# A change to a kernel

A Trainium2 kernel in raw Bass. Each change is traced through the code before it is run; then its result is given, and at the end why.

## The inputs

From the reference program:

~~~python
D_MODEL = 1024
BATCH = 1
SEQ = 256
DEPTH = 2
POOL_WINDOWS = (2, 4, 8, 16)
N_POOL_GROUPS = len(POOL_WINDOWS)
POOL_WIDTH = D_MODEL // 2
POOL_GROUP = POOL_WIDTH // N_POOL_GROUPS
POOL_OUT_GROUP = D_MODEL // N_POOL_GROUPS
ATTN_HEADS = 8
HEAD_DIM = 64
ATTN_WIDTH = ATTN_HEADS * HEAD_DIM
MOBA_BLOCK = 256
MOBA_TOPK = 3
Q_CHUNK = 16
N_BRANCHES = 2
IN_WIDTH = POOL_WIDTH + 3 * ATTN_WIDTH + N_BRANCHES * D_MODEL
PEER_HEADS = 8
PEER_NKEYS = 128
PEER_EXPERTS = PEER_NKEYS * PEER_NKEYS
PEER_QDIM = 256
PEER_HALF = PEER_QDIM // 2
PEER_TOPK = 16
TOKEN_CHUNK = 128
EPS = 1e-6
kernel_name = "hybrid_pool_moba_peer_trunk"
_drawn_inputs = setup_inputs
def setup_inputs(seed: int = 0) -> dict:
    key = jax.random.key(seed)
    ks = jax.random.split(key, 14)
    f = jnp.float32
    nrm = lambda k_, shape, s: jax.random.normal(k_, shape, f) * s
    return {
        "x": nrm(ks[0], (BATCH, SEQ, D_MODEL), 1.0),
        "mix_norm": 1.0 + nrm(ks[1], (DEPTH, D_MODEL), 0.02),
        "w_in": nrm(ks[2], (DEPTH, D_MODEL, IN_WIDTH), D_MODEL ** -0.5),
        "w_pool": nrm(ks[3], (DEPTH, N_POOL_GROUPS, POOL_GROUP, POOL_OUT_GROUP), POOL_GROUP ** -0.5),
        "pool_scale": 1.0 + nrm(ks[4], (DEPTH, D_MODEL), 0.02),
        "w_attn_up": nrm(ks[5], (DEPTH, ATTN_WIDTH, D_MODEL), ATTN_WIDTH ** -0.5),
        "w_out": nrm(ks[6], (DEPTH, D_MODEL, D_MODEL), D_MODEL ** -0.5),
        "ffn_norm": 1.0 + nrm(ks[7], (DEPTH, D_MODEL), 0.02),
        "peer_wq": nrm(ks[8], (DEPTH, D_MODEL, PEER_HEADS * PEER_QDIM), D_MODEL ** -0.5),
        "peer_keys": nrm(ks[9], (DEPTH, 2, PEER_NKEYS, PEER_HALF), PEER_HALF ** -0.5),
        "peer_u": nrm(ks[10], (DEPTH, PEER_EXPERTS, D_MODEL), D_MODEL ** -0.5),
        "peer_v": nrm(ks[11], (DEPTH, PEER_EXPERTS, D_MODEL), PEER_HEADS ** -0.5),
        "final_norm": 1.0 + nrm(ks[12], (D_MODEL,), 0.02),
    }
def setup_inputs(seed=0):
    import zlib
    import numpy as np
    out = dict(_drawn_inputs(seed))
    spreads = {}
    factors = {}
    for name, (base, spread) in spreads.items():
        noise = np.random.default_rng([zlib.crc32(name.encode()), seed]).standard_normal(out[name].shape)
        drawn = base * np.exp(spread * noise) if base else spread * noise
        out[name] = __import__('jax').numpy.asarray(drawn.astype(out[name].dtype))
    for name, factor in factors.items():
        out[name] = (out[name] * factor).astype(out[name].dtype)
    return out
~~~

## The kernel

This version passes the check below. Parts that the changes do not touch are left out, as marked.

~~~python
from contextlib import ExitStack
from math import ceil
import numpy as np
import concourse.bass as bass
from concourse import mybir
F32 = mybir.dt.float32
U32 = mybir.dt.uint32
ALU = mybir.AluOpType
ACT = mybir.ActivationFunctionType
AX = mybir.AxisListType
P = 128
S = 256
NT = S // P
D = 1024
KC = D // P
HEADS, DH = 8, 64
WINDOWS = (2, 4, 8, 16)
NG = len(WINDOWS)
GOUT = D // NG
AW = HEADS * DH
NA = AW // P
PH, NK, TOPK = 8, 128, 16
NHP = 2 * PH
HK = PH * TOPK
EXPERTS = NK * NK
EPS = 1e-6
LOWEST = -3.0e38
MASKED = -1.0e30
BANK = 512
GELU_C = (2.0 / np.pi) ** 0.5
MIX_START = 3
CHUNK_TICKS = (5, 6, 7, 8, 9, 10, 12, 13, 14, 15, 17, 18, 20, 21, 23, 24, 25, 26, 31, 32.5, 34, 35.5,
               42, 45, 48, 51, 54, 57, 60, 63)
EASY = range(29, 46)
CW = 256
CHUNK = KC * CW
UPW = 512
C_Q, C_K, C_V, C_P, C_GATE = 0, 2, 4, 6, 8
C_UP = C_GATE + 8
C_OUT = C_UP + 2
C_PQ = C_OUT + 4
CHUNKS = C_PQ + 8
W_SLOTS = 2
HELD = 12
HELD_CHUNKS = range(C_UP, C_UP + HELD)
SLOT_CHUNKS = [c for c in range(CHUNKS) if c not in HELD_CHUNKS]
EARLY = C_UP
HEAD_PAIRS = [(hd, hd + 2) for hd in range(HEADS) if hd % 4 < 2]
HEAD_ORDER = [hd for heads in HEAD_PAIRS for hd in heads]
RING = 7
TICKS = HK // 2
DIAGS = 3
COLS = 16
NEVER = 1 << 30
DMA_SCRATCH = 2048
OUTS = 4
REACH = max(WINDOWS)
C_ID = 0
C_IOTA = C_ID + P
C_DIST = C_IOTA + TOPK
C_SHORT = C_DIST + S
C_END = C_SHORT + NG * REACH
G_FFN, G_POOL, G_FINAL = 0, KC, 2 * KC
G_ROWS = 3 * KC
KEYS = 2 * NK
SIDE = KEYS + 2 * KC
def constants():
    c = np.zeros((P, C_END), np.float32)
    c[:, C_ID:C_ID + P] = np.eye(P, dtype=np.float32)
    c[:, C_IOTA:C_IOTA + TOPK] = np.arange(TOPK)
    q, k = np.arange(P)[:, None] + (NT - 1) * P, np.arange(S)[None, :]
    c[:, C_DIST:C_SHORT] = np.where(k <= q, k - q, MASKED)
    for g, w in enumerate(WINDOWS):
        c[:, C_SHORT + g * REACH:C_SHORT + (g + 1) * REACH] = w / np.minimum(np.arange(REACH) + 1, w)
    return c
def weight_chunks(w_in, w_attn_up, w_out, peer_wq):
    depth = w_in.shape[0]
    def cut(w, width):
        k = w.shape[1] // P
        return w.reshape(depth, k, P, -1, width).transpose(0, 3, 2, 1, 4).reshape(depth, -1, P, k * width)
    w_in = np.concatenate([w_in[:, :, AW:4 * AW], w_in[:, :, :AW], w_in[:, :, 4 * AW:]], axis=2)
    return np.concatenate([cut(w_in, CW), cut(w_attn_up, UPW), cut(w_out, CW), cut(peer_wq, CW)], axis=1)
def sides(mix_norm, ffn_norm, peer_keys):
    depth = mix_norm.shape[0]
    gains = np.stack([mix_norm, ffn_norm], axis=1).reshape(depth, 2 * KC, P).transpose(0, 2, 1)
    return np.concatenate([peer_keys.transpose(0, 3, 1, 2).reshape(depth, P, KEYS), gains], axis=2)
def gain_rows(ffn_norm, pool_scale, final_norm):
    depth = ffn_norm.shape[0]
    rows = np.stack([ffn_norm, pool_scale, np.broadcast_to(final_norm, ffn_norm.shape)], axis=1)
    return rows.reshape(depth, G_ROWS, P)
def build(nc, consts, chunks, uv, x, side, rows, w_pool, pool_scale, out):
    depth = side.shape[0]
    windows = depth * NT
    with ExitStack() as ctx:
        def sb(name, shape, dt=F32):
            return ctx.enter_context(nc.sbuf_tensor(name, shape, dt))
        def sem(name):
            return ctx.enter_context(nc.semaphore(name))
# ... lines 99 to 119 left out
        stat = sb("stat", [P, 2, 3])
        warm = sb("warm", [P, 3])
# ... lines 122 to 130 left out
        cabf = sb("cabf", [P, 2, TOPK])
        picked = sb("picked", [P, 2, TOPK])
        cmax = sb("cmax", [P, 1])
        gsum = sb("gsum", [P, 1])
        prob = sb("prob", [P, HK])
        expert = sb("expert", [P, HK], U32)
        last_halves = sb("last_halves", [P, 2, 2], U32)
        buf1 = sb("buf1", [P, 2 * D])
        gates = buf1[:, :]
        pqT = score = buf1[:, :].rearrange("p (a n) -> p a n", a=NHP)
        buf2 = sb("buf2", [P, HEADS * S])
        soft = softT = buf2[:, :].rearrange("p (h n) -> p h n", h=HEADS)
        later_kT = soft[:, HEAD_PAIRS[-1][0]:HEAD_PAIRS[-1][1] + 1:2, :]
# ... lines 144 to 147 left out
        ring = sb("ring", [P, RING, 2 * D])
# ... lines 149 to 153 left out
        wgt = sb("wgt", [P, COLS])
        diag = sb("diag", [P, DIAGS, P])
        gelu_bias = sb("gelu_bias", [P, 1])
        banks = [ctx.enter_context(nc.psum_tensor(f"bank{i}", [P, BANK], F32)) for i in range(6)]
        ybank = [ctx.enter_context(nc.psum_tensor(f"ybank{i}", [P, BANK], F32)) for i in range(2)]
        row_landed = [sem(f"row_landed{i}") for i in range(RING)]
        last_v_landed = [sem(f"last_v_landed{r}") for r in range(2)]
        held_landed = [sem(f"held_landed{i}") for i in range(HELD)]
        w_landed = [sem(f"w_landed{i}") for i in range(W_SLOTS)]
        early_landed = [sem(f"early_landed{i}") for i in range(1, RING)]
        x_in = [sem(f"x_in{t}") for t in range(NT)]
        ident_in = sem("ident_in")
        tables_in = sem("tables_in")
# ... lines 167 to 174 left out
        ssq_done = sem("ssq_done")
        rinv_done = sem("rinv_done")
        root_done = sem("root_done")
# ... lines 178 to 194 left out
        wgt_done = sem("wgt_done")
        diag_done = sem("diag_done")
        dve_summed = sem("dve_summed")
        pe_summed = sem("pe_summed")
        x_final = sem("x_final")
        gained = sem("gained")
        normed_a, normed_v = sem("normed_a"), sem("normed_v")
        bias_set = sem("bias_set")
        def x_of(tile):
            return xs[:, tile * D:(tile + 1) * D]
        def normed(t):
            return buf2[:, t * D:(t + 1) * D]
        def blocks(b):
            return b[:, :].rearrange("p (k n) -> p k n", n=P)
        def when(w, tick):
            return TICKS * (w - 1) + MIX_START + tick
# ... lines 211 to 215 left out
        def query_tick(w, h):
            return when(w, CHUNK_TICKS[C_PQ + h]) if w else first_queries[h]
        def score_tick(w, h):
            return query_tick(w, h) + (2 if w else 1.5)
        def head_tick(w, h, step):
            if w == 0:
                return first_heads[h][step]
            return when(w, (last_heads if w == windows - 1 else later_heads)[h] + 2 * step)
        shared = {when(w, ceil(n)) for w in range(1, windows) for n in (*CHUNK_TICKS, *EASY)} | {ceil(n) for n in first_queries}
        shared |= {TICKS * w for w in range(1, windows)}
        def rows_on_tensor(t):
            if t == windows * TICKS - 1:
                return ()
            return (1,) if t in shared else (0, 1)
        def rows_on_vector(t):
            return tuple(r for r in range(2) if r not in rows_on_tensor(t))
        def experts_of(w, h):
            return PH * w + h + 2
        def tensor_rows(t):
            return sum(len(rows_on_tensor(i)) for i in range(t))
        def vector_rows(t):
            return 2 * t - tensor_rows(t)
        def advance(running, tick):
            for mix in running:
                while mix[1] <= tick:
                    mix[1] = next(mix[0], NEVER)
        def streamed(mixes, stream_row):
            running = [[mix, -NEVER] for mix in mixes]
            advance(running, -1)
            for t in range(windows * TICKS):
                for r in range(2):
                    stream_row(t, r)
                    advance(running, t - (1 - r) / 2)
        job, reads, freed = {}, [], {}
        def slot_turn(w, c):
            return w * len(SLOT_CHUNKS) + SLOT_CHUNKS.index(c) - EARLY
        def early(w, c):
            return w == 0 and c < EARLY
        def filled_bank(engine, w, name):
            engine.wait_ge(bank_full, job[w, name] + 1)
            return banks[job[w, name] % len(banks)]
        def read(w, name):
            done = reads[job[w, name]]
            return done, sum(d is done for d in reads[:job[w, name] + 1])
        def claimed(pe, w, name, reader):
            n = len(reads)
            job[w, name] = n
            reads.append(reader)
            if n >= len(banks):
                done = reads[n - len(banks)]
                pe.wait_ge(done, sum(d is done for d in reads[:n - len(banks) + 1]))
            return banks[n % len(banks)]
        def everywhere(pe, w, row, name):
            for n in range(2):
                b = claimed(pe, w, f"{name}{n}", v_done)
                for j in range(4):
                    r = row + 4 * n + j
                    ins = pe.matmul(b[:, j * P:(j + 1) * P], ident[0:G_ROWS, r:r + 1].to_broadcast([G_ROWS, P]),
                                    gains[:, :], start=True, stop=True)
                ins.then_inc(bank_full, 1)
# ... lines 276 to 278 left out
            def claim(name, reader):
                return claimed(pe, w, name, reader)
            def filled(name, ins):
                ins.then_inc(bank_full, 1)
                return bank_full, job[w, name] + 1
            def turn(name, reader, lo, n):
                b = claim(name, reader)
                for j in range(n):
                    ins = pe.transpose(b[:, j * P:(j + 1) * P], x_of(tile)[:, (lo + j) * P:(lo + j + 1) * P], ident)
                filled(name, ins)
            def turn_mixed(n):
                lo, blocks_ = ((0, 4), (4, 2), (6, 2))[n]
                pe.wait_ge(x_mixed, OUTS * w + (lo + blocks_) // 2)
                turn(f"g{n}", a_done, lo, blocks_)
            def weights(c, width=CW):
                def split(rows):
                    return [rows[:, lo:lo + width] for lo in range(0, rows.shape[1], width)]
# ... lines 296 to 305 left out
            def through(c, ins):
                ins.then_inc(w_used, 1)
                freed[w, c] = (w_used, sum(s is w_used for s, _ in freed.values()) + 1)
            def due(c):
                return query_tick(w, c - C_PQ) if c >= C_PQ else when(w, CHUNK_TICKS[c])
# ... lines 311 to 341 left out
                def side(r, b, ks):
                    for k in ks:
                        if r == 0 and k in (4, 6):
                            pe.wait_ge(*read(w, f"g{k // 2 - 1}"))
                        ins = pe.matmul(b[:, 0:P], wt[k][:, r * P:(r + 1) * P], hT[:, k, :],
                                        start=(k == 0), stop=(k == KC - 1))
                    return ins
                def scores(r, b):
                    pe.wait_ge(*read(w, f"pq0{'ab'[r]}"))
                    filled(f"score0{'ab'[r]}", pe.matmul(b[:, 0:NK], pqT[:, r, :], keysT[:, r, :],
                                                         start=True, stop=True))
# ... lines 353 to 469 left out
        def tensor_final(pe):
            yield TICKS * (windows - 1) + 46
            pe.wait_ge(gains_in, 16 * depth)
            everywhere(pe, windows, G_FINAL, "final")
        def tensor_row(pe, t, r):
            w, n = t // TICKS, t % TICKS
            if n == r == 0:
                pe.wait_ge(x_final, 2 * w)
            last = w == windows - 1
            if last and n == TICKS // 2 and r == 0:
                pe.wait_ge(x_mixed, OUTS * windows)
                pe.wait_ge(dve_summed, vector_rows(t))
                for m in range(2):
                    pe.matmul(ybank[m][:, :], ident, x_of(w % NT)[:, m * BANK:(m + 1) * BANK], start=False, stop=False)
            if r not in rows_on_tensor(t):
                return
            nth = tensor_rows(t) + rows_on_tensor(t).index(r)
            pe.wait_ge(diag_done, nth + 1)
            for m in range(2):
                ins = pe.matmul(ybank[m][:, :], diag[:, nth % DIAGS, :],
                                ring[:, (2 * t + r) % RING, D + m * BANK:D + (m + 1) * BANK],
                                start=(nth == tensor_rows(w * TICKS)),
                                stop=(nth == tensor_rows((w + 1) * TICKS) - 1))
            ins.then_inc(pe_summed, 1)
        def scalar_mix(act, w):
            tile, layer = w % NT, w // NT
            width = (tile + 1) * P
            def copy_out(name, dst, view=blocks, func=ACT.Copy, scale=1.0):
                act.activation(dst, view(filled_bank(act, w, name)), func, scale=scale).then_inc(a_done, 1)
            def flat(b):
                return b[:, :]
            def first(n):
                return lambda b: b[:, 0:n * P].rearrange("p (k n) -> p k n", n=P)
            def squares(n):
                act.activation(junk, x_of(tile), ACT.Square, accum_out=stat[:, n, 0:1]).then_inc(ssq_done, 1)
            def root(n):
                act.wait_ge(rinv_done, 2 * w + n + 1)
                act.activation(stat[:, n, 2:3], stat[:, n, 1:2], ACT.Sqrt).then_inc(root_done, 1)
                act.wait_ge(root_done, 2 * w + n + 1)
            def turned(n):
                b = filled_bank(act, w, f"g{n}")
                for j, k in enumerate((range(4), range(4, 6), range(6, 8))[n]):
                    ins = act.activation(hT[:, k, :], b[:, j * P:(j + 1) * P], ACT.Copy, scale=gainT[:, 1, k:k + 1])
                ins.then_inc(a_done, 1)
            def gate(c):
                if w:
                    act.wait_ge(expert_ready, experts_of(w - 1, 2 * c + 1))
                copy_out(f"gate{c}", gates[:, c * BANK:(c + 1) * BANK], flat, ACT.Tanh, 0.5)
            def exps(n):
                for hd in HEAD_PAIRS[n]:
                    act.wait_ge(smax_done, HEADS * w + HEAD_ORDER.index(hd) + 1)
                    act.activation(soft[:, hd, 0:width], soft[:, hd, 0:width], ACT.Exp, bias=smax[:, hd:hd + 1],
                                   accum_out=ssum[:, hd:hd + 1]).then_inc(exp_done, 1)
            def normalise(lo):
                act.wait_ge(srec_done, w + 1)
                for hd in range(lo, lo + 2):
                    act.activation(soft[:, hd, 0:width], soft[:, hd, 0:width], ACT.Copy,
                                   scale=srec[:, hd:hd + 1]).then_inc(soft_done, 1)
            def soft_out(n):
                copy_out(f"soft{n}", softT[:, 2 * n:2 * n + 2, 0:width],
                         lambda b: b[:, :].rearrange("p (h n) -> p h n", n=S)[:, :, 0:width])
# ... lines 531 to 535 left out
            else:
                act.wait_ge(x_final, 2 * (w - NT + 1))
            squares(0)
            yield when(w, 2)
# ... lines 540 to 623 left out
        def top(act, w, h):
            act.wait_ge(cmax_done, PH * w + h + 1)
            act.activation(prob[:, h * TOPK:(h + 1) * TOPK], cv[:, :], ACT.Exp, bias=cmax[:, 0:1],
                           accum_out=gsum[:, 0:1]).then_inc(top_exp, 1)
        def scalar_tops(act, w):
            for h in range(0 if w else 1, PH):
                yield head_tick(w, h, 1) + 0.5
                top(act, w, h)
        act_steps = [0]
        def act_stepped(ins):
            ins.then_inc(act_step, 1)
            act_steps[0] += 1
        def scalar_row(act, t, r):
            w, n = t // TICKS, t % TICKS
            c = (2 * t + r) % COLS
            if n % (TOPK // 2) == r == 0:
                act.wait_ge(prob_ready, PH * w + n // (TOPK // 2) + 1)
            act.wait_ge(dot_done, 2 * t + r + 1)
            act_stepped(act.activation(sq[:, r:r + 1], dots[:, c:c + 1], ACT.Square))
            act.activation(half_p[:, c:c + 1], dots[:, c:c + 1], ACT.Copy, scale=prob[:, 2 * n + r:2 * n + r + 1])
            act.wait_ge(act_step, act_steps[0])
            act_stepped(act.activation(arg[:, r:r + 1], sq[:, r:r + 1], ACT.Identity, scale=0.044715 * GELU_C,
                                       bias=gelu_bias[:, 0:1]))
            act.wait_ge(act_step, act_steps[0])
            act_stepped(act.activation(th[:, r:r + 1], arg[:, r:r + 1], ACT.Tanh, scale=dots[:, c:c + 1]))
            act.wait_ge(act_step, act_steps[0])
            ins = act.activation(wgt[:, c:c + 1], th[:, r:r + 1], ACT.Identity, scale=half_p[:, c:c + 1],
                                 bias=half_p[:, c:c + 1])
            if r in rows_on_vector(t):
                ins.then_inc(wgt_done, 1)
                return
            act_stepped(ins)
            nth = tensor_rows(t) + rows_on_tensor(t).index(r)
            act.wait_ge(act_step, act_steps[0])
            if nth >= DIAGS:
                act.wait_ge(pe_summed, nth - DIAGS + 1)
            act.activation(diag[:, nth % DIAGS, :], ident, ACT.Copy, scale=wgt[:, c:c + 1]).then_inc(diag_done, 1)
        steps = [0]
        def step(ins):
            ins.then_inc(dve_step, 1)
            steps[0] += 1
        def settle(dve):
            dve.wait_ge(dve_step, steps[0])
        def inverse_mean(dve, m):
            dve.wait_ge(ssq_done, m + 1)
            mean = stat[:, m % 2, 1:2]
            step(dve.tensor_scalar(mean, stat[:, m % 2, 0:1], 1.0 / D, EPS, ALU.mult, ALU.add))
            settle(dve)
            dve.reciprocal(mean, mean).then_inc(rinv_done, 1)
        def vector_mix(dve, w):
            tile, layer = w % NT, w // NT
            width = (tile + 1) * P
            def bank(name):
                return filled_bank(dve, w, name)
            def search(vals, idxs, data, each, eights):
                for lo in eights:
                    if lo:
                        for r in each:
                            step(dve.match_replace(data(r), vals(r)[:, 0:8], data(r), LOWEST))
                        settle(dve)
                    for r in each:
                        step(dve.max(vals(r)[:, lo:lo + 8], data(r)))
                    settle(dve)
                    for r in each:
                        step(dve.max_index(idxs(r)[:, lo:lo + 8], vals(r)[:, lo:lo + 8], data(r)))
                    settle(dve)
            def key_search(h, each=range(2), eights=(0,)):
                search(lambda r: sv[:, r, :], lambda r: si[:, r, :], lambda r: score[:, 2 * h + r, :], each, eights)
            def all_sums(sums, n):
                step(dve.tensor_tensor(sums, sv[:, 0, 0:n].unsqueeze(2).to_broadcast([P, n, n]),
                                       sv[:, 1, 0:n].unsqueeze(1).to_broadcast([P, n, n]), ALU.add))
                step(dve.tensor_copy(sif[:, :, 0:n], si[:, :, 0:n]))
                settle(dve)
            def places(n, bits):
                step(dve.tensor_scalar(cab[:, 0, 0:n], ci[:, 0:n], bits, None, ALU.logical_shift_right))
                step(dve.tensor_scalar(cab[:, 1, 0:n], ci[:, 0:n], 2 ** bits - 1, None, ALU.bitwise_and))
                settle(dve)
                step(dve.tensor_copy(cabf[:, :, 0:n], cab[:, :, 0:n]))
                settle(dve)
            def maximum():
                dve.tensor_scalar(cmax[:, :], cv[:, 0:1], -1.0, None, ALU.mult).then_inc(cmax_done, 1)
            def sum_search(h, eight):
                cand = score[:, 2 * h:2 * h + 2, :].rearrange("p a k -> p (a k)")
                if eight == 0:
                    all_sums(cand.rearrange("p (i j) -> p i j", i=TOPK), TOPK)
                    if PH * w + h:
                        dve.wait_ge(top_exp, PH * w + h)
                search(lambda r: cv[:, :], lambda r: ci[:, :], lambda r: cand, range(1), (eight,))
                if eight:
                    maximum()
                    places(TOPK, 4)
            def pick_side(a, lo, n, hot):
                best = hot.shape[2]
                these = slice(lo, lo + n)
                step(dve.tensor_tensor(hot, cabf[:, a, these].unsqueeze(2).to_broadcast([P, n, best]),
                                       iota16[:, 0:best].unsqueeze(1).to_broadcast([P, n, best]), ALU.is_equal))
                settle(dve)
                step(dve.tensor_tensor(hot, hot, sif[:, a, 0:best].unsqueeze(1).to_broadcast([P, n, best]),
                                       ALU.mult))
                settle(dve)
                step(dve.tensor_reduce(picked[:, a, these], hot, AX.X, ALU.add))
                settle(dve)
            def experts(h, lo, n):
                these = slice(lo, lo + n)
                step(dve.scalar_tensor_tensor(out=picked[:, 0, these], in0=picked[:, 0, these], scalar=float(NK),
                                              in1=picked[:, 1, these], op0=ALU.mult, op1=ALU.add))
                settle(dve)
                if w == windows - 1 and h == PH - 1:
                    for side in range(2):
                        step(dve.tensor_scalar(last_halves[:, side, :], picked[:, 0, TOPK - 2:TOPK], 2.0,
                                               float(2 * layer * EXPERTS + side), ALU.mult, ALU.add))
                    settle(dve)
                dve.tensor_scalar(expert[:, h * TOPK + lo:h * TOPK + lo + n], picked[:, 0, these],
                                  float(layer * EXPERTS), None, ALU.add).then_inc(expert_ready, 1)
            def one_hot(h):
                return score[:, 2 * h:2 * h + 2, :].rearrange("p a (k i) -> p (a k) i", i=TOPK)
            def first_experts():
                for r in range(2):
                    dve.wait_ge(*read(w, f"score0{'ab'[r]}"))
                    key_search(0, (r,))
                sums = tmp[:, 0:64]
                square = sums.rearrange("p (i j) -> p i j", i=8)
                all_sums(square, 8)
                search(lambda r: cv[:, :], lambda r: ci[:, :], lambda r: sums, range(1), (0,))
                places(8, 3)
                for a in range(2):
                    pick_side(a, 0, 8, square)
                experts(0, 0, 8)
            def weigh_heads(h):
                mine = prob[:, h * TOPK:(h + 1) * TOPK]
                dve.wait_ge(top_exp, PH * w + h + 1)
                step(dve.reciprocal(gsum[:, :], gsum[:, :]))
                settle(dve)
                dve.tensor_scalar(mine, mine, gsum[:, 0:1], 0.5, ALU.mult, ALU.mult).then_inc(prob_ready, 1)
            yield when(w, 2)
            inverse_mean(dve, 2 * w)
# ... lines 760 to 790 left out
            dve.wait_ge(exp_done, HEADS * (w + 1))
            dve.reciprocal(srec[:, :], ssum[:, :]).then_inc(srec_done, 1)
            dve.wait_ge(p_copied, w + 1)
            if tile == 0:
# ... lines 795 to 887 left out
        def hand_over(dve, w):
            if w:
                dve.wait_ge(dot_done, HK * w)
            dve.wait_ge(root_done, 2 * w + 2)
            dve.wait_ge(x_mixed, OUTS * (w + 1))
            for n in range(2):
                cols = slice(n * BANK, (n + 1) * BANK)
                dve.scalar_tensor_tensor(out=tok[:, cols], in0=x_of(w % NT)[:, cols], scalar=stat[:, 1, 2:3],
                                         in1=filled_bank(dve, w, f"gain{n}")[:, :], op0=ALU.mult,
                                         op1=ALU.mult).then_inc(v_done, 1)
            dve.wait_ge(*read(w, "gain1"))
        def dot(dve, g):
            at = g % COLS
            dve.wait_ge(row_landed[g % RING], 16 * (g // RING + 1))
            dve.scalar_tensor_tensor(out=ring[:, g % RING, 0:D], in0=ring[:, g % RING, 0:D], scalar=1.0,
                                     in1=tok[:, :], op0=ALU.mult, op1=ALU.mult,
                                     accum_out=dots[:, at:at + 1]).then_inc(dot_done, 1)
        def weighted(dve, t, r):
            w, nth = t // TICKS, vector_rows(t) + rows_on_vector(t).index(r)
            dve.wait_ge(wgt_done, nth + 1)
            if nth > vector_rows(w * TICKS):
                dve.wait_ge(dve_summed, nth)
            else:
                dve.wait_ge(x_mixed, OUTS * (w + 1))
            total, c = x_of(w % NT), (2 * t + r) % COLS
            dve.scalar_tensor_tensor(out=total, in0=ring[:, (2 * t + r) % RING, D:2 * D], scalar=wgt[:, c:c + 1],
                                     in1=total, op0=ALU.mult, op1=ALU.add).then_inc(dve_summed, 1)
        def close(dve, w):
            dve.wait_ge(dve_summed, vector_rows(TICKS * (w + 1)))
            dve.wait_ge(pe_summed, tensor_rows(TICKS * (w + 1)))
            for m in range(2):
                part = x_of(w % NT)[:, m * BANK:(m + 1) * BANK]
                dve.tensor_tensor(part, part, ybank[m][:, :], ALU.add).then_inc(x_final, 1)
        def close_last(dve):
            t = windows * TICKS - 1
            dve.wait_ge(pe_summed, tensor_rows(t))
            for r in range(2):
                g = 2 * t + r
                dve.wait_ge(wgt_done, vector_rows(t) + r + 1)
                dve.wait_ge(last_v_landed[r], 16)
                if r:
                    settle(dve)
                for m in range(2):
                    part = x_of((windows - 1) % NT)[:, m * BANK:(m + 1) * BANK]
                    ins = dve.scalar_tensor_tensor(
                        out=part, in0=ring[:, g % RING, D + m * BANK:D + (m + 1) * BANK],
                        scalar=wgt[:, g % COLS:g % COLS + 1], in1=part if r else ybank[m][:, :],
                        op0=ALU.mult, op1=ALU.add)
                    if r:
                        ins.then_inc(x_final, 1)
                    else:
                        step(ins)
        def vector_row(dve, t, r):
            w, n = t // TICKS, t % TICKS
            if r == 0:
                for was in rows_on_vector(t - 1) if t else ():
                    weighted(dve, t - 1, was)
                if n == 0:
                    hand_over(dve, w)
            dot(dve, 2 * t + r)
            if r and n == 0 and w:
                close(dve, w - 1)
        def final_scalar(act, tile):
            w = windows - NT + tile
            if tile:
                act.activation(warm[:, 2:3], gelu_bias[:, :], ACT.Sqrt)
            act.wait_ge(x_final, 2 * (w + 1))
            act.activation(gates[:, 0:D], x_of(tile), ACT.Square, accum_out=stat[:, tile, 0:1]).then_inc(ssq_done, 1)
            if tile == 0:
                yield TICKS * (windows - 1) + 50.5
            act.wait_ge(rinv_done, 2 * windows + tile + 1)
            act.activation(stat[:, tile, 2:3], stat[:, tile, 1:2], ACT.Sqrt).then_inc(root_done, 1)
            act.wait_ge(root_done, 2 * windows + tile + 1)
            act.wait_ge(gained, 2 * tile + 1)
            act.activation(normed(tile)[:, 0:BANK], normed(tile)[:, 0:BANK], ACT.Copy,
                           scale=stat[:, tile, 2:3]).then_inc(normed_a, 1)
        def final_vector(dve, tile):
            dve.wait_ge(x_final, 2 * (windows - NT + tile + 1))
            for n in range(2):
                cols = slice(n * BANK, (n + 1) * BANK)
                dve.tensor_tensor(normed(tile)[:, cols], x_of(tile)[:, cols],
                                  filled_bank(dve, windows, f"final{n}")[:, :], ALU.mult).then_inc(gained, 1)
            inverse_mean(dve, 2 * windows + tile)
            if tile == 0:
                yield TICKS * (windows - 1) + 51.5
            dve.wait_ge(root_done, 2 * windows + tile + 1)
            dve.wait_ge(gained, 2 * tile + 2)
            dve.tensor_scalar(normed(tile)[:, BANK:D], normed(tile)[:, BANK:D], stat[:, tile, 2:3], None,
                              ALU.mult).then_inc(normed_v, 1)
        def first_final(part, due):
            yield due
            yield from part
        with nc.Block(no_gpsimd_drain=True) as block:
            @block.tensor
            def _(pe):
                streamed([tensor_mix(pe, w) for w in range(windows)] + [tensor_final(pe)],
                         lambda t, r: tensor_row(pe, t, r))
            @block.scalar
            def _(act):
                act.dma_start(cst[:, 0:C_DIST], consts[:, 0:C_DIST]).then_inc(ident_in, 16)
                act.dma_start(beside[:, :], side[0]).then_inc(side_in, 16)
                act.dma_start(gains[:, :], rows[0]).then_inc(gains_in, 16)
                act.wait_ge(bias_set, 1)
                streamed([mix(act, w) for w in range(windows) for mix in (scalar_mix, scalar_tops)]
                         + [first_final(final_scalar(act, 0), TICKS * (windows - 1) + 48)],
                         lambda t, r: scalar_row(act, t, r))
                for _ in final_scalar(act, 1):
                    pass
            @block.vector
            def _(dve):
                dve.memset(gelu_bias[:, :], GELU_C).then_inc(bias_set, 1)
                streamed([vector_mix(dve, w) for w in range(windows)]
                         + [first_final(final_vector(dve, 0), TICKS * (windows - 1) + 49)],
                         lambda t, r: vector_row(dve, t, r))
                close_last(dve)
                for _ in final_vector(dve, 1):
                    pass
            @block.gpsimd
            def _(pool):
                half_rows = uv.rearrange("n (h d) -> (n h) d", h=2)
                for g in range(windows * HK):
                    w, at = g // HK, g % HK
                    if g == 0:
                        pool.wait_ge(expert_ready, 1)
                    elif g == 8:
                        pool.wait_ge(expert_ready, 2)
                    elif at % TOPK == 0:
                        pool.wait_ge(expert_ready, experts_of(w, at // TOPK))
                    if g >= RING:
                        t, r = divmod(g - RING, 2)
                        if r in rows_on_tensor(t):
                            pool.wait_ge(pe_summed, tensor_rows(t) + rows_on_tensor(t).index(r) + 1)
                        else:
                            pool.wait_ge(dve_summed, vector_rows(t) + rows_on_vector(t).index(r) + 1)
                    if g < windows * HK - 2:
                        pool.indirect_dma_start(
                            ring[:, g % RING, :], None, uv,
                            bass.IndirectOffsetOnAxis(ap=expert[:, at:at + 1], axis=0)
                        ).then_inc(row_landed[g % RING], 16)
                    else:
                        r = g % 2
                        pool.indirect_dma_start(
                            ring[:, g % RING, 0:D], None, half_rows,
                            bass.IndirectOffsetOnAxis(ap=last_halves[:, 0, r:r + 1], axis=0)
                        ).then_inc(row_landed[g % RING], 16)
                for r in range(2):
                    g = windows * HK - 2 + r
                    pool.indirect_dma_start(
                        ring[:, g % RING, D:2 * D], None, half_rows,
                        bass.IndirectOffsetOnAxis(ap=last_halves[:, 1, r:r + 1], axis=0)
                    ).then_inc(last_v_landed[r], 16)
            @block.sync
            def _(sp):
                def chunk(w, c):
                    if c in HELD_CHUNKS:
                        if w % NT:
                            return
                        if w:
                            sp.wait_ge(*freed[w - 1, c])
                        dst, landed = held[:, c - C_UP, :], held_landed[c - C_UP]
                    elif early(w, c):
                        i = c % (RING - 1)
                        if c >= RING - 1:
                            sp.wait_ge(*freed[w, c - RING + 1])
                        dst, landed = ring[:, i + 1, :], early_landed[i]
                    else:
                        n = slot_turn(w, c)
                        if n >= W_SLOTS:
                            was_in, was = divmod(n - W_SLOTS + EARLY, len(SLOT_CHUNKS))
                            sp.wait_ge(*freed[was_in, SLOT_CHUNKS[was]])
                        dst, landed = wring[:, n % W_SLOTS, :], w_landed[n % W_SLOTS]
                    sp.dma_start(dst, chunks[w // NT, c, :, :]).then_inc(landed, 16)
                def heads(layer):
                    sp.wait_ge(bank_full, job[NT * layer - 1, f"score{PH - 1}"] + 1)
                    sp.dma_start(beside[:, :], side[layer]).then_inc(side_in, 16)
                    sp.wait_ge(bank_full, job[NT * layer - 1, "gain1"] + 1)
                    sp.dma_start(gains[:, :], rows[layer]).then_inc(gains_in, 16)
                sp.dma_start(x_of(0), x[0, 0:P, :]).then_inc(x_in[0], 16)
                for w in range(windows):
                    tile, layer = w % NT, w // NT
                    for c in range(CHUNKS):
                        if tile == 0 and layer and c == 0:
                            heads(layer)
                        chunk(w, c)
                        if w == 0 and c == C_V:
                            sp.dma_start(cst[:, C_DIST:], consts[:, C_DIST:]).then_inc(tables_in, 16)
                        if tile == 0 and c == C_P:
                            if layer:
                                sp.wait_ge(bank_full, job[w - 1, "pool1"] + 1)
                                sp.wait_ge(*read(w - 1, "pool1"))
                            sp.dma_start(wpool[:, :, :], w_pool[layer].rearrange("g c o -> c g o")
                                         ).then_inc(wpool_in, 16)
                            if layer == 0:
                                sp.dma_start(ring[:, 0, 0:D], pool_scale[0:1, :].to_broadcast([P, D])
                                             ).then_inc(scale_in, 16)
                        if w == 0 and c == C_PQ:
                            sp.dma_start(x_of(1), x[0, P:, :]).then_inc(x_in[1], 16)
                for t in range(NT):
                    for n, done in ((1, normed_v), (0, normed_a)):
                        cols = slice(n * BANK, (n + 1) * BANK)
                        sp.wait_ge(done, t + 1)
                        sp.dma_start(out[0, t * P:(t + 1) * P, cols], normed(t)[:, cols]).then_inc(out_in, 16)
                sp.wait_ge(out_in, 16 * 2 * NT)
def kernel(**inputs):
    import concourse.bacc as bacc
# ... lines 1093 to 1106 left out
    for name, v in laid.items():
        v = np.ascontiguousarray(v)
        arrays[f"in_{name}"] = v
        args.append(nc.dram_tensor(f"in_{name}", v.shape, mybir.dt.from_np(v.dtype), kind="ExternalInput").ap())
    out = nc.dram_tensor("trunk_out", (1, S, D), F32, kind="ExternalOutput").ap()
# ... lines 1112 to 1115 left out
~~~

## The check

Each version is built for the chip and then run in the instruction-level simulator with its race detector on. The run must end, and the outputs must be finite and agree with the reference within bounds. A version can fail by a data race, a semaphore race, a deadlock, NaN or inf, wrong values, a read of memory that it has not written, or a refusal by the build. The simulator fills memory that was never written with NaN and refuses most reads of bytes that still belong to an earlier tile. The race detector takes semaphore waits and drains, with what follows from them, as order. Queue order serves between TensorE's matmuls and transposes, except in the row-tile case below; on another engine it does not order a compute instruction's write after an earlier compute instruction's read, whatever the distance. It also counts as data races, when nothing orders them, two engines on one PSUM bank and 32-partition quadrant, reads included; two matmuls from different row tiles of one tiling mode into one bank and quadrant; and two Pool instructions in which different Q7 cores both read or both write the same 16 partitions, the cores being counted from each operand's start partition. A wait on an engine's compute instruction covers its earlier compute instructions. Most reads of SBUF or PSUM bytes last written under another tensor's name are refused, padding included.

## Change 1, to the kernel above

~~~diff
--- before.py
+++ after.py
@@ -54,6 +54,7 @@
 NEVER = 1 << 30
 DMA_SCRATCH = 2048
 OUTS = 4
+HALVED = 4
 REACH = max(WINDOWS)
 C_ID = 0
 C_IOTA = C_ID + P
@@ -134,7 +135,8 @@
         gsum = sb("gsum", [P, 1])
         prob = sb("prob", [P, HK])
         expert = sb("expert", [P, HK], U32)
-        last_halves = sb("last_halves", [P, 2, 2], U32)
+        last_halves = sb("last_halves", [P, 2, HALVED], U32)
+        half_ssq = sb("half_ssq", [P, 1])
         buf1 = sb("buf1", [P, 2 * D])
         gates = buf1[:, :]
         pqT = score = buf1[:, :].rearrange("p (a n) -> p a n", a=NHP)
@@ -157,7 +159,7 @@
         banks = [ctx.enter_context(nc.psum_tensor(f"bank{i}", [P, BANK], F32)) for i in range(6)]
         ybank = [ctx.enter_context(nc.psum_tensor(f"ybank{i}", [P, BANK], F32)) for i in range(2)]
         row_landed = [sem(f"row_landed{i}") for i in range(RING)]
-        last_v_landed = [sem(f"last_v_landed{r}") for r in range(2)]
+        last_v_landed = [sem(f"last_v_landed{i}") for i in range(HALVED)]
         held_landed = [sem(f"held_landed{i}") for i in range(HELD)]
         w_landed = [sem(f"w_landed{i}") for i in range(W_SLOTS)]
         early_landed = [sem(f"early_landed{i}") for i in range(1, RING)]
@@ -224,13 +226,12 @@
         shared = {when(w, ceil(n)) for w in range(1, windows) for n in (*CHUNK_TICKS, *EASY)} | {ceil(n) for n in first_queries}
         shared |= {TICKS * w for w in range(1, windows)}
         def rows_on_tensor(t):
-            if t == windows * TICKS - 1:
-                return ()
             return (1,) if t in shared else (0, 1)
         def rows_on_vector(t):
             return tuple(r for r in range(2) if r not in rows_on_tensor(t))
         def experts_of(w, h):
             return PH * w + h + 2
+        halved_from = windows * HK - HALVED
         def tensor_rows(t):
             return sum(len(rows_on_tensor(i)) for i in range(t))
         def vector_rows(t):
@@ -485,11 +486,14 @@
                 return
             nth = tensor_rows(t) + rows_on_tensor(t).index(r)
             pe.wait_ge(diag_done, nth + 1)
-            for m in range(2):
+            halved = 2 * t + r >= halved_from
+            if halved:
+                pe.wait_ge(last_v_landed[2 * t + r - halved_from], 16)
+            for m in range(1 if halved else 2):
+                rows_here = tensor_rows((w + 1) * TICKS) - (HALVED if last and m else 0)
                 ins = pe.matmul(ybank[m][:, :], diag[:, nth % DIAGS, :],
                                 ring[:, (2 * t + r) % RING, D + m * BANK:D + (m + 1) * BANK],
-                                start=(nth == tensor_rows(w * TICKS)),
-                                stop=(nth == tensor_rows((w + 1) * TICKS) - 1))
+                                start=(nth == tensor_rows(w * TICKS)), stop=(nth == rows_here - 1))
             ins.then_inc(pe_summed, 1)
         def scalar_mix(act, w):
             tile, layer = w % NT, w // NT
@@ -730,7 +734,7 @@
                 settle(dve)
                 if w == windows - 1 and h == PH - 1:
                     for side in range(2):
-                        step(dve.tensor_scalar(last_halves[:, side, :], picked[:, 0, TOPK - 2:TOPK], 2.0,
+                        step(dve.tensor_scalar(last_halves[:, side, :], picked[:, 0, TOPK - HALVED:TOPK], 2.0,
                                                float(2 * layer * EXPERTS + side), ALU.mult, ALU.add))
                     settle(dve)
                 dve.tensor_scalar(expert[:, h * TOPK + lo:h * TOPK + lo + n], picked[:, 0, these],
@@ -919,24 +923,22 @@
                 part = x_of(w % NT)[:, m * BANK:(m + 1) * BANK]
                 dve.tensor_tensor(part, part, ybank[m][:, :], ALU.add).then_inc(x_final, 1)
         def close_last(dve):
-            t = windows * TICKS - 1
-            dve.wait_ge(pe_summed, tensor_rows(t))
-            for r in range(2):
-                g = 2 * t + r
-                dve.wait_ge(wgt_done, vector_rows(t) + r + 1)
-                dve.wait_ge(last_v_landed[r], 16)
-                if r:
+            before = tensor_rows(halved_from // 2)
+            part = x_of(NT - 1)[:, BANK:D]
+            dve.wait_ge(pe_summed, before)
+            for i in range(HALVED):
+                g = halved_from + i
+                dve.wait_ge(diag_done, before + i + 1)
+                dve.wait_ge(last_v_landed[i], 16)
+                if i:
                     settle(dve)
-                for m in range(2):
-                    part = x_of((windows - 1) % NT)[:, m * BANK:(m + 1) * BANK]
-                    ins = dve.scalar_tensor_tensor(
-                        out=part, in0=ring[:, g % RING, D + m * BANK:D + (m + 1) * BANK],
-                        scalar=wgt[:, g % COLS:g % COLS + 1], in1=part if r else ybank[m][:, :],
-                        op0=ALU.mult, op1=ALU.add)
-                    if r:
-                        ins.then_inc(x_final, 1)
-                    else:
-                        step(ins)
+                ins = dve.scalar_tensor_tensor(out=part, in0=ring[:, g % RING, D + BANK:2 * D],
+                                               scalar=wgt[:, g % COLS:g % COLS + 1],
+                                               in1=part if i else ybank[1][:, :], op0=ALU.mult, op1=ALU.add)
+                if i == HALVED - 1:
+                    ins.then_inc(x_final, 1)
+                else:
+                    step(ins)
         def vector_row(dve, t, r):
             w, n = t // TICKS, t % TICKS
             if r == 0:
@@ -947,33 +949,61 @@
             dot(dve, 2 * t + r)
             if r and n == 0 and w:
                 close(dve, w - 1)
-        def final_scalar(act, tile):
-            w = windows - NT + tile
-            if tile:
-                act.activation(warm[:, 2:3], gelu_bias[:, :], ACT.Sqrt)
-            act.wait_ge(x_final, 2 * (w + 1))
-            act.activation(gates[:, 0:D], x_of(tile), ACT.Square, accum_out=stat[:, tile, 0:1]).then_inc(ssq_done, 1)
-            if tile == 0:
-                yield TICKS * (windows - 1) + 50.5
-            act.wait_ge(rinv_done, 2 * windows + tile + 1)
-            act.activation(stat[:, tile, 2:3], stat[:, tile, 1:2], ACT.Sqrt).then_inc(root_done, 1)
-            act.wait_ge(root_done, 2 * windows + tile + 1)
-            act.wait_ge(gained, 2 * tile + 1)
-            act.activation(normed(tile)[:, 0:BANK], normed(tile)[:, 0:BANK], ACT.Copy,
-                           scale=stat[:, tile, 2:3]).then_inc(normed_a, 1)
-        def final_vector(dve, tile):
-            dve.wait_ge(x_final, 2 * (windows - NT + tile + 1))
+        def final_scalar(act):
+            act.wait_ge(x_final, 2 * (windows - 1))
+            act.activation(gates[:, 0:D], x_of(0), ACT.Square, accum_out=stat[:, 0, 0:1]).then_inc(ssq_done, 1)
+            yield TICKS * (windows - 1) + 50.5
+            act.wait_ge(rinv_done, 2 * windows + 1)
+            act.activation(stat[:, 0, 2:3], stat[:, 0, 1:2], ACT.Sqrt).then_inc(root_done, 1)
+            act.wait_ge(root_done, 2 * windows + 1)
+            act.wait_ge(gained, 1)
+            act.activation(normed(0)[:, 0:BANK], normed(0)[:, 0:BANK], ACT.Copy,
+                           scale=stat[:, 0, 2:3]).then_inc(normed_a, 1)
+        def final_vector(dve):
+            dve.wait_ge(x_final, 2 * (windows - 1))
             for n in range(2):
                 cols = slice(n * BANK, (n + 1) * BANK)
-                dve.tensor_tensor(normed(tile)[:, cols], x_of(tile)[:, cols],
+                dve.tensor_tensor(normed(0)[:, cols], x_of(0)[:, cols],
                                   filled_bank(dve, windows, f"final{n}")[:, :], ALU.mult).then_inc(gained, 1)
-            inverse_mean(dve, 2 * windows + tile)
-            if tile == 0:
-                yield TICKS * (windows - 1) + 51.5
-            dve.wait_ge(root_done, 2 * windows + tile + 1)
-            dve.wait_ge(gained, 2 * tile + 2)
-            dve.tensor_scalar(normed(tile)[:, BANK:D], normed(tile)[:, BANK:D], stat[:, tile, 2:3], None,
+            step(dve.tensor_copy(last_gain, filled_bank(dve, windows, "final0")[:, :]))
+            inverse_mean(dve, 2 * windows)
+            yield TICKS * (windows - 1) + 51.5
+            dve.wait_ge(root_done, 2 * windows + 1)
+            dve.wait_ge(gained, 2)
+            dve.tensor_scalar(normed(0)[:, BANK:D], normed(0)[:, BANK:D], stat[:, 0, 2:3], None,
                               ALU.mult).then_inc(normed_v, 1)
+        all_summed = tensor_rows(windows * TICKS)
+        last_gain = gates[:, D:D + BANK]
+        def last_scalar(act):
+            act.activation(warm[:, 2:3], gelu_bias[:, :], ACT.Sqrt)
+            act.wait_ge(x_final, 2 * windows - 1)
+            act.activation(gates[:, BANK:D], x_of(1)[:, BANK:D], ACT.Square,
+                           accum_out=stat[:, 1, 0:1]).then_inc(ssq_done, 1)
+            act.wait_ge(pe_summed, all_summed)
+            act.activation(gates[:, 0:BANK], ybank[0][:, :], ACT.Square, accum_out=half_ssq[:, 0:1]
+                           ).then_inc(ssq_done, 1)
+            act.wait_ge(rinv_done, 2 * windows + 2)
+            act.activation(stat[:, 1, 2:3], stat[:, 1, 1:2], ACT.Sqrt).then_inc(root_done, 1)
+            act.wait_ge(root_done, 2 * windows + 2)
+            act.wait_ge(gained, 3)
+            act.activation(normed(1)[:, BANK:D], normed(1)[:, BANK:D], ACT.Copy,
+                           scale=stat[:, 1, 2:3]).then_inc(normed_a, 1)
+        def last_vector(dve):
+            dve.wait_ge(x_final, 2 * windows - 1)
+            dve.tensor_tensor(normed(1)[:, BANK:D], x_of(1)[:, BANK:D],
+                              filled_bank(dve, windows, "final1")[:, :], ALU.mult).then_inc(gained, 1)
+            mean = stat[:, 1, 1:2]
+            dve.wait_ge(ssq_done, 2 * windows + 2)
+            step(dve.tensor_scalar(mean, stat[:, 1, 0:1], 1.0 / D, EPS, ALU.mult, ALU.add))
+            settle(dve)
+            dve.wait_ge(ssq_done, 2 * windows + 3)
+            step(dve.scalar_tensor_tensor(out=mean, in0=half_ssq[:, 0:1], scalar=1.0 / D, in1=mean,
+                                          op0=ALU.mult, op1=ALU.add))
+            settle(dve)
+            dve.reciprocal(mean, mean).then_inc(rinv_done, 1)
+            dve.wait_ge(root_done, 2 * windows + 2)
+            dve.scalar_tensor_tensor(out=normed(1)[:, 0:BANK], in0=ybank[0][:, :], scalar=stat[:, 1, 2:3],
+                                     in1=last_gain, op0=ALU.mult, op1=ALU.mult).then_inc(normed_v, 1)
         def first_final(part, due):
             yield due
             yield from part
@@ -989,19 +1019,17 @@
                 act.dma_start(gains[:, :], rows[0]).then_inc(gains_in, 16)
                 act.wait_ge(bias_set, 1)
                 streamed([mix(act, w) for w in range(windows) for mix in (scalar_mix, scalar_tops)]
-                         + [first_final(final_scalar(act, 0), TICKS * (windows - 1) + 48)],
+                         + [first_final(final_scalar(act), TICKS * (windows - 1) + 48)],
                          lambda t, r: scalar_row(act, t, r))
-                for _ in final_scalar(act, 1):
-                    pass
+                last_scalar(act)
             @block.vector
             def _(dve):
                 dve.memset(gelu_bias[:, :], GELU_C).then_inc(bias_set, 1)
                 streamed([vector_mix(dve, w) for w in range(windows)]
-                         + [first_final(final_vector(dve, 0), TICKS * (windows - 1) + 49)],
+                         + [first_final(final_vector(dve), TICKS * (windows - 1) + 49)],
                          lambda t, r: vector_row(dve, t, r))
                 close_last(dve)
-                for _ in final_vector(dve, 1):
-                    pass
+                last_vector(dve)
             @block.gpsimd
             def _(pool):
                 half_rows = uv.rearrange("n (h d) -> (n h) d", h=2)
@@ -1019,23 +1047,22 @@
                             pool.wait_ge(pe_summed, tensor_rows(t) + rows_on_tensor(t).index(r) + 1)
                         else:
                             pool.wait_ge(dve_summed, vector_rows(t) + rows_on_vector(t).index(r) + 1)
-                    if g < windows * HK - 2:
+                    if g < halved_from:
                         pool.indirect_dma_start(
                             ring[:, g % RING, :], None, uv,
                             bass.IndirectOffsetOnAxis(ap=expert[:, at:at + 1], axis=0)
                         ).then_inc(row_landed[g % RING], 16)
                     else:
-                        r = g % 2
+                        i = g - halved_from
                         pool.indirect_dma_start(
                             ring[:, g % RING, 0:D], None, half_rows,
-                            bass.IndirectOffsetOnAxis(ap=last_halves[:, 0, r:r + 1], axis=0)
+                            bass.IndirectOffsetOnAxis(ap=last_halves[:, 0, i:i + 1], axis=0)
                         ).then_inc(row_landed[g % RING], 16)
-                for r in range(2):
-                    g = windows * HK - 2 + r
+                for i in range(HALVED):
                     pool.indirect_dma_start(
-                        ring[:, g % RING, D:2 * D], None, half_rows,
-                        bass.IndirectOffsetOnAxis(ap=last_halves[:, 1, r:r + 1], axis=0)
-                    ).then_inc(last_v_landed[r], 16)
+                        ring[:, (halved_from + i) % RING, D:2 * D], None, half_rows,
+                        bass.IndirectOffsetOnAxis(ap=last_halves[:, 1, i:i + 1], axis=0)
+                    ).then_inc(last_v_landed[i], 16)
             @block.sync
             def _(sp):
                 def chunk(w, c):
@@ -1083,7 +1110,7 @@
                         if w == 0 and c == C_PQ:
                             sp.dma_start(x_of(1), x[0, P:, :]).then_inc(x_in[1], 16)
                 for t in range(NT):
-                    for n, done in ((1, normed_v), (0, normed_a)):
+                    for n, done in ((0, normed_v), (1, normed_a)) if t else ((0, normed_a), (1, normed_v)):
                         cols = slice(n * BANK, (n + 1) * BANK)
                         sp.wait_ge(done, t + 1)
                         sp.dma_start(out[0, t * P:(t + 1) * P, cols], normed(t)[:, cols]).then_inc(out_in, 16)
~~~

### Trace

1. Hunks, in order.
 - `HALVED = 4`.
 - `last_halves` grows from [P,2,2] to [P,2,4]; `half_ssq` [P,1] is new; `last_v_landed` becomes four semaphores.
 - `rows_on_tensor` loses its empty last tick; `halved_from` is added.
 - `tensor_row`: the last four rows wait on `last_v_landed` and write `ybank[0]` only; the `stop` count differs per bank.
 - `experts`: `last_halves` takes four columns of `picked`.
 - `close_last`: four DVE operations on `ybank[1]` and `x_of(1)[:, BANK:D]`, with one `x_final` increment.
 - `final_scalar`/`final_vector` serve tile 0 only; the latter also copies the "final0" bank into `last_gain`.
 - `last_scalar`/`last_vector` are new for tile 1; their callers change.
 - Pool: four half-row fetches, then four more. Sync: output order.

2. Numbers. With depth 2, `windows`=4, `windows*HK`=512, ticks 0..255, `halved_from`=508, so rows 508..511 are ticks 254 and 255. The largest entry of `shared` is `when(3, 63)` = 128+3+63 = 194. From tick 195 every row is on TensorE. Let T = `tensor_rows(256)`; then `tensor_rows(254)` = T-4 and `rows_on_vector(255)` is empty, so no `weighted` call is lost when the stream ends.

3. PE flags. Row 507 has nth T-5. For bank 1 in the last window `rows_here` = T-4, so stop falls at T-5, which is row 507. Bank 0 stops at T-1, row 511. In earlier windows `last` is false and the count is unchanged. `x_of(1)` enters both banks at tick 224 by the identity matmuls, after all vector rows. So `ybank[0]` ends as the whole first half, and `ybank[1]` lacks rows 508..511.

4. Can the last fetches deadlock? Pool for g=508..511 waits on rows 501..504, all full TensorE rows, and then issues the four second halves with no further wait. PE row 508 waits `last_v_landed[0]`. ACT's diag for row 511 (nth T-1) waits `pe_summed` T-3, met by row 508. Nothing in Pool waits on rows 508 and up, so no cycle forms. Ring slots are 4, 5, 6, 0, freed by the same waits before the second halves are issued.

5. Indices. `picked[:, 0, 12:16]` into [P,4] gives 2*expert+side for ranks 12..15, which are rows 508..511 (at=124..127). The settle precedes the `expert_ready` increment that Pool awaits at at=112. Both halves use column i = g-508. `row_landed` still receives one 16 per g, and each `last_v_landed` reaches exactly 16.

6. `close_last`. `dve.wait_ge(pe_summed, before)` with T-4 covers row 507, whose increment sits on its m=1 matmul, so `ybank[1]` is complete. PE may still write `ybank[0]` then; each ybank is a full 2 KiB bank, and the Trainium skill's PSUM page says that different banks do not collide. For `wgt`, the old `wgt_done` wait is replaced by `diag_done` before+i+1. ACT waits `act_step` for the wgt write before issuing the diag, so wgt is covered. Column reuse is not an issue: 508..511 use columns 12..15 and no later row exists.

7. `part` is overwritten while PE might read `x_of(1)`? The identity matmul at tick 224 precedes row 507 on PE, so the `pe_summed` wait covers it. `hand_over` reads of it are closed by its `read(w, "gain1")` wait. Steps i=1..3 settle the previous in-place result. The operand mix is one PSUM input, one ring slice and one pointer scalar, which is legal for VectorE.

8. `x_final`. `close` gives 2 for each of windows 0..2, making 6; `close_last` adds 1, making 7. The waits are 2*(windows-1) = 6 for tile 0 and 2*windows-1 = 7 for tile 1. PE's largest is 2*3 = 6. The printed waits fit.

9. Other counts. `ssq_done`: 8 from mixes, 9 from tile 0, then 10 and 11; waits are 9 in `inverse_mean(8)`, then 10 and 11. `rinv_done` and `root_done`: 8, 9, 10, awaited at 9 and 10. `gained`: 2 from tile 0, then 3; ACT waits 3, which covers `normed(1)[:, BANK:D]`. All printed increments of each of these semaphores come from one engine. Sync for t=1 sends columns 0:512 on `normed_v`≥2 and 512:1024 on `normed_a`≥2, matching the writers; for t=0 the pairs are unchanged.

10. Is `last_gain` = buf1 columns 1024..1535 free at tick 241? Those are score entries 8..11, heads 4 and 5 of window 3. The schedules `later_heads` and `last_heads` are left out, but Pool's fetch of g=464 needs head 5's experts, and the dot for g=464 sits on DVE at tick 232. Were those experts issued after that dot, DVE would already block itself, in the old code too. So heads 4 and 5 end before tick 241 in DVE order. Every printed search, one-hot and reduce on that region is followed by `settle`, which orders the new write after those reads. PE's pqT reads precede the score bank fills that those searches wait on.

11. Does anything destroy `last_gain` later? ACT squares write `gates` 0:D only, in both finals, ending at column 1023. The copy is a `step`, and `inverse_mean` settles after it, so the last read is ordered. The "final0" bank is filled at tick 238, and the only later PE writes are to ybanks, so the second read of that bank is sound. The bytes carry the same tensor name, `buf1`.

12. ACT side of the tail. `act.wait_ge(pe_summed, all_summed)` orders the read of `ybank[0]` after row 511. DVE reads `ybank[0]` only after `ssq_done` 11 and `root_done` 10, so ACT's read is over and PE's writes are behind it. During the ACT square, DVE can touch the "final1" bank but not `ybank[0]`. `half_ssq` is written by `accum_out` before `ssq_done` 11, ahead of its only reader. The junk write over `gates` 0:D follows tile 0's square through `rinv_done` 9.

13. Statistics. `stat[:, 1, 0]` was last read by DVE for m=7, before `rinv_done` 8, which ACT has awaited. The mean becomes ssq(second half)/D + EPS + ssq(first half)/D, with settles between; then reciprocal, Sqrt on ACT, and scale. `stat[:, 1, 2]` had its last printed reader in `hand_over(3)`, awaited through v_done and then `dot_done`, so ACT's rewrite is ordered after it. The first half is multiplied by inverse rms and the final0 gain once; the second by final1 in `last_vector` and by inverse rms on ACT. Values agree with the reference form.

14. Space. The growth is 16 bytes in `last_halves` and one [P,1] tensor; the total cannot be formed because allocations are left out. Two extra semaphores are few against the 256 on the core, of which some are reserved.

15. Weighing. No traced place leaves a missing order, a wrong count or wrong arithmetic. The riskiest new access is the `last_gain` write over score memory, closed by `settle(dve)` in the head searches and by head 5's experts having to precede the dot of row 464. Next is `ybank[0]`, read by two engines, closed by `dve.wait_ge(ssq_done, 2 * windows + 3)`. The forecast is a pass, with remaining doubt on left-out lines.

Verdict before the run: it passes the check (chance of passing: 88 in 100).

### Result

The version passed the check. It also gave the right result on a Trainium2 chip.

## Why change 1 passed

A near version failed with a data race:

~~~text
PsumBankConflict: PSUM bank conflict (core 0): Activation READ(ybank0) and the earlier DVE READ(ybank0) both use PSUM bank 6, partitions 0-31, and nothing orders them: the earlier instruction is DVE instruction #1885 and engine Activation is only synchronized with DVE instructions through #1883.
Prior Instruction I-13707 : DVE TensorTensor wait:S[pe_summed]>=381 out=[dt.float32@buf2_set+1024:[[2048, 128], [1, 512]]] in=[dt.float32@ybank0_set:[[512, 128], [1, 512]], dt.float32@buf1_set+1024:[[2048, 128], [1, 512]]] op=AluOpType.mult  update:S[gained]++1
[cut]
~~~

From that version to this one:

~~~diff
--- before.py
+++ after.py
@@ -993,6 +993,4 @@
             dve.tensor_tensor(normed(1)[:, BANK:D], x_of(1)[:, BANK:D],
                               filled_bank(dve, windows, "final1")[:, :], ALU.mult).then_inc(gained, 1)
-            dve.wait_ge(pe_summed, all_summed)
-            dve.tensor_tensor(normed(1)[:, 0:BANK], ybank[0][:, :], last_gain, ALU.mult).then_inc(gained, 1)
             mean = stat[:, 1, 1:2]
             dve.wait_ge(ssq_done, 2 * windows + 2)
@@ -1005,7 +1003,6 @@
             dve.reciprocal(mean, mean).then_inc(rinv_done, 1)
             dve.wait_ge(root_done, 2 * windows + 2)
-            dve.wait_ge(gained, 4)
-            dve.tensor_scalar(normed(1)[:, 0:BANK], normed(1)[:, 0:BANK], stat[:, 1, 2:3], None,
-                              ALU.mult).then_inc(normed_v, 1)
+            dve.scalar_tensor_tensor(out=normed(1)[:, 0:BANK], in0=ybank[0][:, :], scalar=stat[:, 1, 2:3],
+                                     in1=last_gain, op0=ALU.mult, op1=ALU.mult).then_inc(normed_v, 1)
         def first_final(part, due):
             yield due
~~~

The weak place is `ybank[0]`. In the last window this bank is not added into `x_of(1)`, so two engines read it directly: ACT in the Square with `accum_out=half_ssq[:, 0:1]`, and DVE in the last multiply.

`act.wait_ge(pe_summed, all_summed)` orders only PE's writes before ACT. What separates the two readers is `dve.wait_ge(ssq_done, 2 * windows + 3)`. Count 11 is that Square's own increment, and the DVE read comes after it, and after `root_done` 10, which ACT raises later still.

The near version instead read `ybank[0]` in a `tensor_tensor` placed before these waits, behind `dve.wait_ge(pe_summed, all_summed)`. Both readers then hung on the same PE count, and neither waited for the other. The message names DVE #1885, with `pe_summed>=381`, and an ACT read of bank 6, with ACT ordered only through #1883. The ACT instruction is likely the half Square, the only printed ACT read of that bank.

Rule: two engines, reads included, may not share a PSUM bank and quadrant unordered. The check and the message state it, and the Trainium skill's PSUM page measures read-with-read collisions as errors. The near version on a chip: not run. Folding the gain into the final `scalar_tensor_tensor` leaves one late DVE read.

The trace in hindsight. The forecast was right. Step 12 decided it: it orders the DVE read of `ybank[0]` after `ssq_done` 11 and `root_done` 10. Step 15 names the line, though it ranks the `last_gain` write as riskier than the two readers of `ybank[0]`. Recounted: 508..511 use ring slots 4, 5, 6, 0 and `wgt` columns 12..15; T is 381 by the near message; `x_final` ends at 7. Step 10 met left-out schedules and got around them through row 464 at tick 232. Step 14 left the space total open, and the build that passed settles it.

To carry over. When a tail reads an accumulator's PSUM bank directly from two engines, check that one reader waits on the other's completion; a shared wait on TensorE's count orders neither reader against the other.
